# A change to a kernel

A Trainium2 kernel in raw Bass. Each change is traced through the code before it is run; then its result is given, and at the end why.

## The inputs

From the reference program:

~~~python
D_MODEL = 2048
BATCH = 1
SEQ = 256
DEPTH = 2
PLE_DIM = 256
POOL_EXPAND = 2
E_POOL = POOL_EXPAND * D_MODEL
POOL_WINDOWS = (2, 4, 8, 16)
N_POOL_GROUPS = len(POOL_WINDOWS)
G_POOL = E_POOL // N_POOL_GROUPS
N_HEADS = D_MODEL // 128
Q_RANK = 512
KV_RANK = 512
NOPE_DIM = 128
ROPE_DIM = 64
V_DIM = 128
QK_DIM = NOPE_DIM + ROPE_DIM
E_MLA = N_HEADS * V_DIM
ROPE_THETA = 10000.0
Q_BLOCK = 128
SM_SCALE = QK_DIM ** -0.5
NEG_INF = -1e30
EPS = 1e-6
N_POOL_LAYERS = (DEPTH + 1) // 2
N_MLA_LAYERS = DEPTH // 2
MLA_IN_DIM = Q_RANK + KV_RANK + ROPE_DIM + E_MLA
DEPTH_2 = 1
MEM_LEN = 256
HEAD_DIM = 64
A_WIDTH = 3 * D_MODEL // 8
A_HEADS = A_WIDTH // HEAD_DIM
A_PATTERNS = ((128, 1), (512, 4), (2048, 16))
B_WIDTH = D_MODEL // 4
B_HEADS = B_WIDTH // HEAD_DIM
BLOCK_Q = 128
C_HEADS = 4
C_VW = 3 * D_MODEL // 8
C_DV = C_VW // C_HEADS
C_DK = C_DV // 2
C_KW = C_HEADS * C_DK
C_GATE_RANK = 16
C_GATE_TAU = 16.0
C_CHUNK = 64
MIX_WIDTH = A_WIDTH + B_WIDTH + C_VW
def setup_inputs(seed=0):
    out = dict(first_inputs(seed))
    for name, value in second_inputs(seed + 1).items():
        if name != "x":
            out[name + "_2"] = value
    return out
def setup_inputs(seed=0):
    import zlib
    import numpy as np
    out = dict(_drawn_inputs(seed))
    spreads = {}
    factors = {'pool_scale': 2.949,
     'mla_q_norm': 4.87,
     'mla_kv_norm': 3.716,
     'ple_norm': 8.0,
     'mem_norm_2': 8.0,
     'f_bias_2': 64.0,
     'c_gate_b_2': 7.554,
     'c_norm_2': 5.779,
     'norm_cross_2': 8.0,
     'conv_b_2': 38.233,
     'norm_ffn_2': 8.0}
    for name, (base, spread) in spreads.items():
        noise = np.random.default_rng([zlib.crc32(name.encode()), seed]).standard_normal(out[name].shape)
        drawn = base * np.exp(spread * noise) if base else spread * noise
        out[name] = __import__('jax').numpy.asarray(drawn.astype(out[name].dtype))
    for name, factor in factors.items():
        out[name] = (out[name] * factor).astype(out[name].dtype)
    return out
~~~

## The kernel

This version passes the check below. Parts that the changes do not touch are left out, as marked.

~~~python
import math
from collections import defaultdict
from contextlib import ExitStack, contextmanager
import numpy as np
import concourse.bass as bass
from concourse import mybir
F32, F32R, I32 = mybir.dt.float32, mybir.dt.float32r, mybir.dt.int32
ACT = mybir.ActivationFunctionType
ALU = mybir.AluOpType
AXX = mybir.AxisListType.X
D = 2048
T = 256
KT = D // 128
NCH = D // 512
# ... lines 15 to 31 left out
D_FF = 5504
FKT = D_FF // 128
BUCKETS, MAX_DIST = 32, 2048
# ... lines 35 to 43 left out
assert Z_FL == 8 * ZW and 12 * ZW <= Z_W - 16
# ... lines 45 to 54 stand in the diff
HEAD_UNITS = {c: UNITS_END["uq"] + sum(8 if kind == "gate" else 2 for kind, _ in HEAD_CHUNKS[:n + 1]) for n, c in enumerate(HEAD_CHUNKS)}
STEP_UNITS = [3, 3] + [2, 3] * 6 + [0] * 4
# ... lines 57 to 73 left out
    for _, name, row in GAINS:
# ... lines 75 to 85 left out
def shape_constants():
# ... lines 87 to 95 left out
    half = BUCKETS // 2
# ... lines 97 to 118 left out
class Tally:
    def __init__(self):
        self.n, self.reg, self.per = defaultdict(int), None, {}
    def at(self, name, k=0):
        v = self.n.get(name, 0) + k
        return self.reg * self.per[name] + v if self.reg is not None and self.per.get(name) else v
    def add(self, name, k=1):
        self.n[name] = self.n.get(name, 0) + k
    @contextmanager
    def loop(self, reg, turns, **per):
        begin = dict(self.n)
        self.reg, self.per = reg, per
        yield
        got = {k: v - begin.get(k, 0) for k, v in self.n.items() if v != begin.get(k, 0)}
        assert got == {k: v for k, v in per.items() if v}, f"loop counts {got}, said {per}"
        for k, v in got.items():
# ... lines 135 to 148 stand in the diff
    sems = {}
    def S(name):
        if name not in sems:
            sems[name] = ctx.enter_context(nc.semaphore(name))
        return sems[name]
    base = (nc.sbuf_base + 63) // 64 * 64
    limit = nc.sbuf_usable_end
    def at(name, off, shape, dt=F32):
        size = int(np.prod(shape[1:])) * 4
        assert base + off + size <= limit, (name, base + off + size - limit)
        return nc.alloc_sbuf_tensor_at(name, shape, dt, offset=base + off)[:]
    pos = [0]
    def fixed(name, shape, dt=F32):
# ... lines 162 to 164 left out
    raw = fixed("raw", [128, RAW, 1024])
    w_hi = fixed("w_hi", [128, RING, 1024], F32R)
    w_lo = fixed("w_lo", [128, RING, 1024], F32R)
# ... lines 168 to 171 left out
    junk = fixed("junk", [128, 512])
    sums = fixed("square_sums", [128, 16, 2, 4])
    ms = fixed("mean_square", [128, 16, 2])
    rt = fixed("root", [128, 16, 2])
    rstd = fixed("rstd", [128, 16, 2])
# ... lines 177 to 179 left out
    def arena(name, off, shape, dt=F32):
        return at(name, A0 + off, shape, dt)
# ... lines 182 to 202 left out
    pgain = arena("post_gain", 98304, [128, D])
    sig = arena("ple_gate", 106496, [128, 2, 2, 512])
    pfeat = arena("ple_features", 116736, [128, 2, T])
# ... lines 206 to 293 left out
    fy = arena("ffn_y", 32768, [128, FKT, T])
# ... lines 295 to 298 left out
    diag, fones = junk[:, 0:256].rearrange("p (t n) -> p t n", n=128), junk[:, 256:384]
# ... lines 300 to 306 stand in the diff
    def TB(b):
        return ps[:, 4 + b, :]
# ... lines 309 to 324 left out
    w_up, w_down = weights(a["w_up_2"][0]), weights(a["w_down_2"][0])
# ... lines 326 to 328 left out
    X_PIECES = [0, 2, 4, 8, 12, 16]
# ... lines 330 to 334 left out
    def products(eng, linear, more=0):
        eng.wait_ge(S("w_used"), UNITS_END[linear] + RING + more)
# ... lines 337 to 353 left out
    def chunk_out(eng, linear, c, of=4):
        n = CHUNKS_END[linear] - of + c
        eng.wait_ge(S(f"mm_free{n % 2}"), n // 2 + 2)
# ... lines 357 to 364 left out
    block = ctx.enter_context(nc.Block())
    @block.sync
    def _(sp):
# ... lines 368 to 377 left out
        def chunk(w, nkt, col, width=512):
            for kts in units_of(nkt, width):
                unit(w[:, kts[0]:kts[-1] + 1, bass.ds(col, width)], kts, width)
        def load(dst, src, sem):
            sp.dma_start(dst, src).then_inc(S(sem), 16)
# ... lines 383 to 410 left out
        with sp.Fori(0, 2) as g, t.loop(g, 2, unit=32):
# ... lines 412 to 426 left out
        for kind, c in HEAD_CHUNKS:
# ... lines 428 to 446 left out
        with sp.Fori(0, 10) as g, t.loop(g, 10, unit=16):
            chunk(w_up, KT, g * 512 + D_FF)
# ... lines 449 to 461 stand in the diff
        t = Tally()
        pe.sem_inc(S("w_used"), RING)
# ... lines 464 to 469 left out
        def to_bank(src, f0, tiles=2):
# ... lines 471 to 476 left out
        def xpose(src, nkt, ready=None):
# ... lines 478 to 481 left out
        def last_banks(n):
            total = t.n["bank"]
            def ready(k):
                if k % 2 == 0:
# ... lines 486 to 501 stand in the diff
                    if ready:
                        ready(k)
                    wh = w_hi[:, slot, n * width:(n + 1) * width]
                    wl = w_lo[:, slot, n * width:(n + 1) * width]
                    for tt in range(2):
                        tok = slice(tt * 128, tt * 128 + 128)
                        dst = MM(s, tt)[:, 0:width]
                        pe.matmul(dst, xhi[:, k, tok], wh, start=k == units[0][0], stop=False)
                        pe.matmul(dst, xhi[:, k, tok], wl, start=False, stop=False)
                        last = pe.matmul(dst, xlo[:, k, tok], wh, start=False, stop=k == units[-1][-1])
                last.then_inc(S("w_used"), 1)
                t.add("unit")
# ... lines 514 to 539 stand in the diff
                pass
        def feature_units(xs, nkt, banks, width=512, ready=None, first=True, halved=False):
            s = t.n.get("chunk", 0) % 2 if first else 1 - t.n.get("chunk", 0) % 2
            pe.wait_ge(S(f"mm_free{s}"), t.at(f"set{s}", 1))
            units = units_of(nkt, width)
            for kts in units:
                slot = t.n.get("unit", 0) % RING
                if not halved or kts[0]:
                    pe.wait_ge(S("w_lo"), t.at("unit", RAW + 1))
                for n, k in enumerate(kts):
# ... lines 550 to 552 left out
                    if halved and k == 1:
                        pe.wait_ge(S("w_lo"), t.at("unit", RAW + 1))
                    if ready:
                        ready(k)
                    for j in range(width // 128):
                        cols = slice(n * width + j * 128, n * width + j * 128 + 128)
# ... lines 559 to 569 left out
        def feature_pairs(xhi, xlo, nkt, width=512, ready=None):
            for _ in pair_units(xhi, xlo, nkt, width, ready):
                pass
        def pair_units(xhi, xlo, nkt, width=512, ready=None):
            s = t.n.get("chunk", 0) % 2
            pe.wait_ge(S(f"mm_free{s}"), t.at(f"set{s}", 1))
            units = units_of(nkt, width)
            for kts in units:
                slot = t.n.get("unit", 0) % RING
                pe.wait_ge(S("w_lo"), t.at("unit", RAW + 1))
                for n, k in enumerate(kts):
                    if ready:
                        ready(k)
                    for j in range(width // 128):
                        cols = slice(n * width + j * 128, n * width + j * 128 + 128)
# ... lines 585 to 595 left out
        def first_chunk(src, source_ready=None, width=512, banks_ready=None, run=chunk, early=0):
# ... lines 597 to 623 left out
        def linear(src, source_ready=None, banks_ready=None, early=0, last=None):
# ... lines 625 to 627 left out
        def columns(xhi=xh, xlo=xl, nkt=KT, turns=2, ready=None, width=512):
# ... lines 629 to 631 left out
        def split_ready(name, before=0):
            return lambda k: pe.wait_ge(S(name), before + k // 2 + 1) if k % 2 == 0 else None
        ready = lambda k: pe.wait_ge(S("x_split"), k // 2 + 1) if k % 2 == 0 and k else None
# ... lines 635 to 658 left out
        def pool_group(pooled, first=False):
# ... lines 660 to 669 left out
        for _ in range(10):
            pe.matmul(ps[:, 7, 0:128], onesq, onesq, start=True, stop=True)
        pool_group(pooled_ready(1), True)
        with pe.Fori(0, WB - 1) as g, t.loop(g, WB - 1, unit=UNITS_POOL, chunk=6, set0=3, set1=3):
            pool_group(pooled_ready(g * 2 + 3))
        pe.wait_ge(S("ident_in"), 16)
# ... lines 676 to 682 stand in the diff
                    if n == 0:
                        pooled = CHUNKS_END["pool"] - 1
                        pe.wait_ge(S(f"mm_free{pooled % 2}"), pooled // 2 + 2)
# ... lines 686 to 699 left out
        chunk(qlh, qll, 4, ready=q_banks[0])
# ... lines 701 to 707 left out
        for tt in range(2):
            last = pe.transpose(TB(b)[0:64, tt * 128:tt * 128 + 128], kpe[:, tt, :], ident)
        last.then_inc(S("t_full"), 1)
        for _ in range(3):
# ... lines 712 to 748 left out
        def mla_heads():
            S_BANK, P_BANK, O_BANK = (TB((t.n["bank"] + b) % 4) for b in range(1, 4))
# ... lines 751 to 785 left out
        for _ in out_units:
            pass
        for _ in range(NCH - 1):
# ... lines 789 to 796 left out
        chunk(xh, xl, KT, ready=keys_ready)
# ... lines 798 to 805 left out
        for u, _ in enumerate(z_units([8])):
# ... lines 807 to 812 left out
        for u, _ in enumerate(z_units([9])):
# ... lines 814 to 844 left out
        for u, _ in enumerate(z_units([10])):
# ... lines 846 to 869 left out
        for u, _ in enumerate(z_units([2])):
# ... lines 871 to 885 left out
        for _ in z_units([3]):
# ... lines 887 to 1010 left out
        chunk(xh, xl, KT, ready=key_turns)
        chunk(xh, xl, KT, ready=early_turns(h, lambda g: chunk_out(pe, "out2", g // 2), 6))
        first_chunk(h, lambda g: chunk_out(pe, "out2", g // 2), early=6)
        def cross_heads():
            values = chunk_units(xmh, xml, KT, ready=split_ready("mem_split", KT // 2))
            T_BANK, S_BANK, P_BANK, O_BANK = TB(0), (TB(1), TB(2)), (TB(3), TB(0)), (TB(1), TB(2))
# ... lines 1017 to 1076 left out
        for units in first_two:
            next(units)
        for units in first_two:
# ... lines 1080 to 1082 left out
        for u, _ in enumerate(chunk_units(xh[:, 12:16], xl[:, 12:16], 4)):
# ... lines 1084 to 1097 left out
        feature_chunk(xhl, KT, 1, ready=rstd_row)
        pe.wait_ge(S("ffn_row_read"), 1)
        with pe.Fori(0, 9) as g, t.loop(g, 9, unit=16, chunk=2, set0=1, set1=1):
            feature_chunk(xhl, KT, 0)
# ... lines 1102 to 1113 stand in the diff
        def hi(k):
            for _ in range(k):
                u = t.n.get("unit", 0)
                if t.reg is not None or u < TOTAL_UNITS:
                    slot = u % RAW
# ... lines 1119 to 1126 stand in the diff
            s = t.n.get("chunk", 0) % 2
            t.add("chunk")
            act.wait_ge(S("w_used"), t.at("unit", RING - LEAD))
            return s
        def skip(units):
            hi(units)
            t.add("chunk")
        def xpose_hi(dst, nkt, g0=None):
            for g in range(nkt // 2):
# ... lines 1136 to 1139 left out
                else:
                    for k in range(2):
                        last = act.activation(dst[:, 2 * g + k, :], bank[:, k * 256:k * 256 + 256], ACT.Copy,
                                              scale=gain[:, g0 + 2 * g + k:g0 + 2 * g + k + 1])
                last.then_inc(S("x_hi"), 1)
                t.add("bank")
        def square(src, dst, scale=1.0, width=512):
            if t.n.get("junk"):
                act.wait_ge(S("junk_written"), t.at("junk"))
# ... lines 1149 to 1198 left out
        def read_out(s, dst, func=ACT.Copy, scale=None, width=512):
# ... lines 1200 to 1210 left out
        def split_hi(dst, src, g, g0, gains=gain):
# ... lines 1212 to 1241 left out
        def lo_part_out(banks, dst=part, nt=4):
# ... lines 1243 to 1253 left out
        def y_hi(n):
            k = slice(Y_PIECES[n], Y_PIECES[n + 1])
            act.activation(yh[:, k, :], y32[:, k, :], ACT.Copy).then_inc(S("y_hi"), 1)
# ... lines 1257 to 1311 left out
        def layer_end(n, slot, next_groups):
            root(slot)
            for c in range(NCH):
                if c:
                    s = chunk(1)
                else:
                    s = t.n["chunk"] % 2
                    t.add("chunk")
                    act.wait_ge(S("w_used"), t.at("unit", RING - LEAD + 1))
# ... lines 1321 to 1326 left out
            for c in range(NCH):
                s = first_chunk(GAIN[f"ple{n}"], h, slot + 1, early=2) if c == 0 else chunk(8) if c < 3 else chunk_with(next_groups)
# ... lines 1329 to 1335 stand in the diff
        for c in range(NCH):
# ... lines 1337 to 1346 left out
        for tt in range(2):
            last = latent(s, tt, 0, MIN_W, 0, 4, 0)
        last.then_inc(S(f"mm_free{s}"), 1)
        s = chunk(8)
        more = Q_RANK - MIN_W
        for tt in range(2):
            latent(s, tt, 0, more, MIN_W, 4, 1)
            last = latent(s, tt, more, MIN_W, Q_RANK, 5, 0)
        last.then_inc(S(f"mm_free{s}"), 1)
# ... lines 1356 to 1361 left out
        for tt in range(2):
# ... lines 1363 to 1365 left out
        for tt in range(2):
# ... lines 1367 to 1617 left out
        def cross_heads():
            S_BANK, P_BANK, O_BANK = (TB(1), TB(2)), (TB(3), TB(0)), (TB(1), TB(2))
# ... lines 1620 to 1671 left out
        with act.Fori(0, 9) as g, t.loop(g, 9, unit=16, chunk=2, conv=1, part=2):
# ... lines 1673 to 1678 left out
        def square_out(c):
# ... lines 1680 to 1688 stand in the diff
            hi(2)
        hi(1)
# ... lines 1691 to 1713 stand in the diff
            act.wait_ge(S("last_added"), tt + 1)
            square(h[:, tt, 1536:2048], sums[:, 12, tt, 3:4])
            act.wait_ge(S("junk_written"), t.at("junk"))
            act.sem_inc(S("last_sums"), 1)
            act.wait_ge(S("last_mean_square"), tt + 1)
            act.activation(rt[:, 12, tt:tt + 1], ms[:, 12, tt:tt + 1], ACT.Sqrt).then_inc(S("last_root"), 1)
# ... lines 1720 to 1726 stand in the diff
        t = Tally()
        dve.sem_inc(S("w_lo"), RAW)
        for name in ("mm_free0", "mm_free1", "t_free0", "t_free1", "t_free2", "t_free3"):
            dve.sem_inc(S(name), 1)
        dve.sem_inc(S("gated"), 2)
        dve.sem_inc(S("part_free"), 1)
        dve.sem_inc(S("at_done"), 4)
        dve.sem_inc(S("at_PTE"), 4)
# ... lines 1735 to 1738 left out
        def lo(k):
            for _ in range(k):
# ... lines 1741 to 1748 stand in the diff
            lo(units)
            s = t.n.get("chunk", 0) % 2
            t.add("chunk")
            dve.wait_ge(S("w_used"), t.at("unit", RING - LEAD))
            return s
        def skip(units):
            lo(units)
            t.add("chunk")
        def xpose_lo(dst, hi_part, nkt, g0=None):
# ... lines 1758 to 1788 left out
        def first_chunk(g0=None, slot=None, between=None, features=None, sem=None, early=0, begun=0):
            ahead = 0 if begun else 2
# ... lines 1791 to 1805 left out
        def mean(slot, width, cols=NCH):
# ... lines 1807 to 1812 left out
        def norm(slot, width=D):
# ... lines 1814 to 1816 left out
        def split_lo(dst, hi_part, src, g, g0, sem, gains=gain):
# ... lines 1818 to 1823 left out
        def step(ins):
            ins.then_inc(S("dve_chain"), 1)
            t.add("chain")
        def stepped():
            dve.wait_ge(S("dve_chain"), t.at("chain"))
# ... lines 1829 to 1921 left out
        def y_lo(n):
            k = slice(Y_PIECES[n], Y_PIECES[n + 1])
            dve.wait_ge(S("y_hi"), n + 1)
            dve.tensor_tensor(yl[:, k, :], y32[:, k, :], yh[:, k, :].bitcast(F32), ALU.subtract).then_inc(S("y_lo"), 1)
# ... lines 1926 to 1998 left out
        def layer_end(n, slot, mixer, *next_groups):
# ... lines 2000 to 2002 left out
            def update(c):
                cols = slice(c * 512, c * 512 + 512)
                if n + c == 0:
                    dve.wait_ge(S("h_in"), 32)
                dve.wait_ge(S("post_gained"), 4 * n + c + 1)
# ... lines 2008 to 2014 stand in the diff
            for c in range(2):
                skip(1)
# ... lines 2017 to 2022 left out
            for c in range(NCH):
# ... lines 2024 to 2029 left out
                dve.wait_ge(S("w_used"), t.at("unit", RING - LEAD))
                k = t.n["chunk"] - 1
                dve.wait_ge(S(f"mm_free{k % 2}"), k // 2 + 2)
# ... lines 2033 to 2039 left out
        def add_gated(c):
            for tt in range(2):
                hc = h[:, tt, c * 512:(c + 1) * 512]
# ... lines 2043 to 2091 left out
        for tt in range(2):
# ... lines 2093 to 2107 left out
            dve.tensor_tensor(xl[:, k, :], TB(t.n["bank"] % 4).rearrange("p (k n) -> p k n", n=T), xh[:, k, :].bitcast(F32), ALU.subtract)\
               .then_inc(S("out_pair"), 1)
            t.add("xh")
        def mla_heads():
            S_BANK, O_BANK = (TB((t.n["bank"] + b) % 4) for b in (1, 3))
# ... lines 2113 to 2296 left out
        def hybrid_heads():
            T_BANK, S_BANK, O_BANK = TB(0), TB(1), TB(3)
# ... lines 2299 to 2344 left out
        def add_chunk(s, col):
            for tt in range(2):
                hc = h[:, tt, bass.ds(col, 512)]
                last = dve.tensor_tensor(hc, hc, MM(s, tt), ALU.add)
            last.then_inc(S(f"mm_free{s}"), 1)
# ... lines 2350 to 2359 left out
        def cross_heads():
            S_BANK, O_BANK = (TB(1), TB(2)), (TB(1), TB(2))
# ... lines 2362 to 2406 left out
        for tt in range(2):
# ... lines 2408 to 2418 left out
        def conv(nt, tile):
# ... lines 2420 to 2433 left out
            dve.sem_inc(S("conv_done"), 1)
# ... lines 2435 to 2438 left out
        def up_sum(dst, banks, nt):
# ... lines 2440 to 2444 left out
            dve.sem_inc(S(f"mm_free{s}"), 1)
        def gate_sum(nt):
            up_sum(fgr, 0, nt)
            dve.sem_inc(S("part_free"), 1)
        def y_out(nt, tile):
            dve.tensor_tensor(fy[:, bass.ds(tile, nt), :], fcv[:, 0:nt, :], fpart[:, 0:nt, :], ALU.mult).then_inc(S("y_pairs"), 1)
            t.add("pair")
            dve.wait_ge(S("y_pairs"), t.at("pair"))
# ... lines 2453 to 2459 stand in the diff
        silu_by_rstd(4)
# ... lines 2461 to 2466 left out
        with dve.Fori(0, 8) as g, t.loop(g, 8, unit=16, chunk=2, chain=7, conv=1, pair=1, part=2):
# ... lines 2468 to 2489 left out
        y_lo(2)
        lo(2)
        gate_sum(3)
# ... lines 2493 to 2519 stand in the diff
            dve.wait_ge(S("last_root"), tt + 1)
            dve.reciprocal(rstd[:, 12, tt:tt + 1], rt[:, 12, tt:tt + 1]).then_inc(S("last_rstd"), 1)
# ... lines 2522 to 2532 stand in the diff
        t = Tally()
        def load(dst, src, sem):
            pool.dma_start(dst, src).then_inc(S(sem), 16)
        def layer_end(n):
            if n == 0:
# ... lines 2538 to 2545 stand in the diff
                    load(memf, a["mem_features"], "mem_in")
                    load(memt, tokens(a["mem_2"][0]), "mem_in")
                cols = slice(c * 512, c * 512 + 512)
# ... lines 2549 to 2552 left out
        load(edge.rearrange("p w n -> p (w n)"), a["c_edge"].broadcast_to([128, 64]), "edge_in")
        load(gain[:, KT:], a["gain_columns"][:, KT:], "gains_in")
        load(ident, a["c_ident"], "ident_in")
# ... lines 2556 to 2569 stand in the diff
        pool.memset(glt, 1.0).then_inc(S("ones_set"), 1)
        load(relone, a["c_rel"], "rel_tables")
# ... lines 2572 to 2586 left out
        for tt in range(2):
# ... lines 2588 to 2597 left out
        pool.wait_ge(S("mix_T"), len(OUT_ORDER) + 1)
        load(memf2, a["mem_features"], "mem_again")
# ... lines 2600 to 2610 stand in the diff
        "mla_w_uq", "mla_w_ukv", "mla_w_out", "ple_w_gate", "ple_w_proj", "mem_2",
# ... lines 2612 to 2627 left out
~~~

## The check

Each version is built for the chip and then run in the instruction-level simulator with its race detector on. The run must end, and the outputs must be finite and agree with the reference within bounds. A version can fail by a data race, a semaphore race, a deadlock, NaN or inf, wrong values, a read of memory that it has not written, or a refusal by the build. The simulator fills memory that was never written with NaN and refuses most reads of bytes that still belong to an earlier tile.

## Change 1, to the kernel above

~~~diff
--- before.py
+++ after.py
@@ -45,10 +45,38 @@
 RAW, RING, LEAD = 8, 4, 3
 LINEARS = [("pool", 160, 24), ("pool_out", 64, 4), ("proj0", 4, 4), ("gate0", 32, 4), ("mla_in", 24, 3), ("uq", 12, 6),
            ("heads", 48, 12), ("mla_out", 32, 4), ("proj1", 4, 4), ("gate1", 32, 4), ("ckv", 8, 1), ("z", 104, 13),
-           ("out2", 32, 4), ("cq", 8, 1), ("cv", 8, 1), ("co", 8, 4), ("up", 176, 22), ("down", 96, 4)]
+           ("out2", 32, 4), ("cq", 8, 1), ("cv", 8, 1), ("co", 8, 4), ("up", 176, 22), ("down", 90, 4)]
 UNITS_END = {n: sum(u for _, u, _ in LINEARS[:k + 1]) for k, (n, _, _) in enumerate(LINEARS)}
 CHUNKS_END = {n: sum(c for _, _, c in LINEARS[:k + 1]) for k, (n, _, _) in enumerate(LINEARS)}
 TOTAL_UNITS = UNITS_END["down"]
+QUADS = [24, 28, 32]
+DOWN_WHOLE = [tuple(range(k, min(k + 2, 43))) for k in (*range(0, 24, 2), 36, 38, 40, 42)]
+DOWN_ENDING = DOWN_WHOLE[:13] + [(k,) for k in range(38, 43)]
+PLAIN = [[("plain", c, kts) for kts in (DOWN_ENDING if c == NCH - 1 else DOWN_WHOLE)] for c in range(NCH)]
+QUAD = [("quad", n, QUADS[n]) for n in range(3)]
+DOWN = [PLAIN[0][:11] + QUAD[:1] + PLAIN[1][:6] + QUAD[1:2] + PLAIN[1][6:12] + QUAD[2:] + PLAIN[1][12:] + PLAIN[0][11:],
+        PLAIN[2][:6] + QUAD[:1] + PLAIN[2][6:13] + QUAD[1:2] + PLAIN[3][:6] + QUAD[2:] + PLAIN[2][13:] + PLAIN[3][6:]]
+def down_tables():
+    loads, released = [], list(range(UNITS_END["up"]))
+    products, quads_end, plain_end = UNITS_END["up"], [], {}
+    for p, steps in enumerate(DOWN):
+        for kind, c, kts in steps:
+            if kind == "plain":
+                loads.append((kts, c))
+                released.append(products)
+                products += 1
+                plain_end[c] = products
+            else:
+                j1, j2 = (kts, kts + 1), (kts + 2, kts + 3)
+                loads += [(j1, 2 * p), (j1, 2 * p + 1), (j2, 2 * p + 1), (j2, 2 * p)]
+                released += [products + 3, products + 3, products + 5, products + 6]
+                products += 7
+                last_quad = products
+        quads_end.append(last_quad)
+    return loads, released, products, quads_end, plain_end
+DOWN_LOADS, RELEASED, TOTAL_PRODUCTS, QUADS_END, PLAIN_END = down_tables()
+assert len(DOWN_LOADS) == TOTAL_UNITS - UNITS_END["up"]
+Y_ORDER = [0, 1, 2, 5, 3, 4]
 HEAD_CHUNKS = [("gate", 3), ("k", 0), ("v", 0), ("k", 1), ("gate", 4), ("v", 1), ("k", 2), ("gate", 5), ("v", 2),
                ("k", 3), ("v", 3), ("gate", 6)]
 BEFORE_HEADS = 3
@@ -135,14 +163,8 @@
             self.n[k] = begin.get(k, 0) + turns * v
         self.reg, self.per = None, {}
 def units_of(nkt, width=512):
-    if nkt == FKT:
-        return [(2 * u, 2 * u + 1) for u in range(19)] + [(k,) for k in range(38, 43)]
     per = 1024 // width if width < 256 else 2
     return [tuple(range(k, min(k + per, nkt))) for k in range(0, nkt, per)]
-def unit_columns(u, reg):
-    tiles = units_of(FKT)
-    single = reg is None and u >= UNITS_END["up"] and len(tiles[(u - UNITS_END["up"]) % len(tiles)]) == 1
-    return slice(0, 512 if single else 1024)
 def build(nc, a, out):
     ctx = ExitStack()
     ctx.enter_context(nc.allow_non_contiguous_dma(reason="narrow weight columns, vectors"))
@@ -300,7 +322,19 @@
     fyl = arena("ffn_y_lo", 32768, [128, FKT, T], F32R)
     fyh = arena("ffn_y_hi", 76800, [128, FKT, T], F32R)
     fgain = arena("final_gain", 0, [128, D])
-    fout = arena("final_out", 8192, [128, 2, D])
+    fsum = arena("ffn_y_sums", 8192, [128, 3, 3, 2, 128])
+    fsl = arena("ffn_y_sums_lo", 8192, [128, 3, 3, 2, 128], F32R)
+    fsh = arena("ffn_y_sums_hi", 17408, [128, 3, 3, 2, 128], F32R)
+    dsum = arena("down_sum", 120832, [128, 512])
+    y_s3, y_s2, y_s4 = (fsum[:, n] for n in range(3))
+    def y_blocks(j, tt):
+        return fy[:, QUADS[0]:QUADS[0] + 12, tt * 128:tt * 128 + 128].rearrange("p (q j k) n -> p q j k n", q=3, j=2)[:, :, j]
+    def down_set(c):
+        return (CHUNKS_END["up"] + c) % 2
+    def down_bank(c, tt):
+        return ps[:, 4 * (c // 2) + 2 * down_set(c) + tt, :]
+    def quad_banks(p):
+        return [ps[:, 4 * (1 - p) + n, :] for n in range(4)]
     ps = ctx.enter_context(nc.psum_tensor("ps", [128, 8, 512], F32))[:]
     def MM(s, tt):
         return ps[:, 2 * s + tt, :]
@@ -449,13 +483,17 @@
             chunk(w_up, KT, g * 512)
         chunk(w_up, KT, 5120 + D_FF, 384)
         chunk(w_up, KT, 5120, 384)
-        for c in range(NCH):
-            chunk(w_down, FKT, c * 512)
+        for kts, c in DOWN_LOADS:
+            u = t.n["unit"]
+            sp.wait_ge(S("w_lo"), RAW + RELEASED[u - RAW] + 1)
+            sp.dma_start(raw[:, u % RAW, 0:512 * len(kts)].rearrange("p (k n) -> p k n", n=512),
+                         w_down[:, kts[0]:kts[-1] + 1, c * 512:c * 512 + 512]).then_inc(S(f"raw_full{u % RAW}"), 16)
+            t.add("unit")
         assert t.n["unit"] == TOTAL_UNITS, t.n
         for tt in range(2):
             for n, (kind, c0) in enumerate(OUT_PIECES):
                 sp.wait_ge(S(f"final_{kind}_out"), 2 * tt + n // 2 + 1)
-                load(out[0, tt * 128:(tt + 1) * 128, c0:c0 + 512], fout[:, tt, c0:c0 + 512], "out_done")
+                load(out[0, tt * 128:(tt + 1) * 128, c0:c0 + 512], h[:, tt, c0:c0 + 512], "out_done")
         sp.wait_ge(S("out_done"), 16 * 2 * len(OUT_PIECES))
     @block.tensor
     def _(pe):
@@ -486,16 +524,16 @@
                     g = total - n + k // 2
                     pe.wait_ge(S(f"t_free{g % 4}"), g // 4 + 2)
             return ready
-        def chunk(xhi, xlo, nkt, width=512, ready=None, half=None):
-            for _ in chunk_units(xhi, xlo, nkt, width, ready, half=half):
+        def chunk(xhi, xlo, nkt, width=512, ready=None):
+            for _ in chunk_units(xhi, xlo, nkt, width, ready):
                 pass
-        def chunk_units(xhi, xlo, nkt, width=512, ready=None, order=None, first=True, half=None):
+        def chunk_units(xhi, xlo, nkt, width=512, ready=None, order=None, first=True):
             s = t.n.get("chunk", 0) % 2 if first else 1 - t.n["chunk"] % 2
             pe.wait_ge(S(f"mm_free{s}"), t.at(f"set{s}", 1))
             units = units_of(nkt, width)
             if order:
                 units = [units[g] for g in order]
-            for kts in units[:-RING] if half else units:
+            for kts in units:
                 slot = t.n.get("unit", 0) % RING
                 pe.wait_ge(S("w_lo"), t.at("unit", RAW + 1))
                 for n, k in enumerate(kts):
@@ -514,26 +552,6 @@
                 if kts is units[-1]:
                     t.add("chunk")
                     t.add(f"set{s}")
-                yield
-            if half:
-                for tt in range(2):
-                    tok = slice(tt * 128, tt * 128 + 128)
-                    dst = MM(s, tt)[:, 0:width]
-                    for m, (k,) in enumerate(units[-RING:]):
-                        slot = (t.n["unit"] + m) % RING
-                        wh, wl = w_hi[:, slot, 0:width], w_lo[:, slot, 0:width]
-                        if tt == 0:
-                            pe.wait_ge(S("w_lo"), t.at("unit", RAW + 1 + m))
-                        pe.matmul(dst, xhi[:, k, tok], wh, start=False, stop=False)
-                        pe.matmul(dst, xhi[:, k, tok], wl, start=False, stop=False)
-                        last = pe.matmul(dst, xlo[:, k, tok], wh, start=False, stop=k == units[-1][-1])
-                        if tt == 0 and k == units[-1][-1]:
-                            last.then_inc(S(half), 1)
-                        if tt == 1:
-                            last.then_inc(S("w_used"), 1)
-                t.add("unit", RING)
-                t.add("chunk")
-                t.add(f"set{s}")
                 yield
         def feature_chunk(xs, nkt, banks, width=512, ready=None):
             for _ in feature_units(xs, nkt, banks, width, ready):
@@ -676,7 +694,7 @@
         ready_ple = split_ready("p_split")
         columns(yh, yl, 32, ready=lambda k: pe.wait_ge(S("y_lo"), Y_PIECES.index(k) + 1) if k in Y_PIECES else None)
         def layer_end(n, ready_ple, last):
-            updated = lambda g: pe.wait_ge(S(f"h_post{n}"), g // 2 + 1)
+            updated = lambda g: pe.wait_ge(S("h_post"), 4 * n + g // 2 + 1)
             for c in range(NCH):
                 chunk(ph, pl, 2, ready=ready_ple if c == 0 else None)
                 if c == 2:
@@ -1102,12 +1120,89 @@
             feature_chunk(xhl, KT, 1)
         feature_chunk(xhl, KT, 0, 384)
         feature_chunk(xhl, KT, 1, 384)
-        def y_ready(k):
-            if k % 8 == 0:
-                pe.wait_ge(S("fy_lo"), k // 8 + 1)
-        for c in range(NCH):
-            chunk(fyh, fyl, FKT, ready=None if c else y_ready, half="down_half" if c == NCH - 1 else None)
-        assert t.n["unit"] == TOTAL_UNITS and t.n["chunk"] == CHUNKS_END["down"], t.n
+        t.add("product", t.n["unit"])
+        def weight_slot(ahead=0):
+            slot = (t.n["product"] + ahead) % RING
+            pe.wait_ge(S("w_lo"), RAW + t.n["product"] + ahead + 1)
+            return w_hi[:, slot], w_lo[:, slot]
+        def times(dst, yh_, yl_, wh, wl, first, final):
+            pe.matmul(dst, yh_, wh, start=first, stop=False)
+            pe.matmul(dst, yh_, wl, start=False, stop=False)
+            return pe.matmul(dst, yl_, wh, start=False, stop=final)
+        def down_pair(p):
+            begun, quads = set(), 0
+            def begins(bank):
+                new = bank not in begun
+                begun.add(bank)
+                return new
+            def y_ready(k):
+                if p == 0 and ("y", k // 8) not in begun:
+                    begun.add(("y", k // 8))
+                    pe.wait_ge(S("fy_lo"), Y_ORDER.index(k // 8) + 1)
+            def plain(c, kts):
+                y_ready(kts[0])
+                wh, wl = weight_slot()
+                for n, k in enumerate(kts):
+                    cols = slice(n * 512, n * 512 + 512)
+                    for tt in range(2):
+                        tok = slice(tt * 128, tt * 128 + 128)
+                        last = times(down_bank(c, tt), fyh[:, k, tok], fyl[:, k, tok], wh[:, cols], wl[:, cols],
+                                     begins((c, tt)), k == FKT - 1)
+                last.then_inc(S("w_used"), 1)
+                t.add("product")
+            def block(dst, name, yh_, yl_, final=False):
+                wh, wl = weight_slot()
+                for n in range(2):
+                    cols = slice(n * 512, n * 512 + 512)
+                    last = times(dst, yh_[:, n], yl_[:, n], wh[:, cols], wl[:, cols], begins(name) if n == 0 else False, final and n == 1)
+                last.then_inc(S("w_used"), 1)
+                t.add("product")
+            def quad(q, k, final):
+                e1, e5, e6, e7 = quad_banks(p)
+                c = 2 * p
+                y1, y2 = slice(k, k + 2), slice(k + 2, k + 4)
+                t0, t1 = slice(0, 128), slice(128, 256)
+                block(e1, "e1", fyh[:, y1, t0], fyl[:, y1, t0], final)
+                block(down_bank(c + 1, 0), (c + 1, 0), fsh[:, 2, q], fsl[:, 2, q])
+                block(e5, "e5", fyh[:, y1, t1], fyl[:, y1, t1], final)
+                block(e7, "e7", fsh[:, 0, q], fsl[:, 0, q], final)
+                block(down_bank(c, 0), (c, 0), fyh[:, y2, t0], fyl[:, y2, t0])
+                block(e6, "e6", fsh[:, 1, q], fsl[:, 1, q], final)
+                block(down_bank(c, 1), (c, 1), fyh[:, y2, t1], fyl[:, y2, t1])
+            def ending(c):
+                for tt in range(2):
+                    tok = slice(tt * 128, tt * 128 + 128)
+                    for m, k in enumerate(range(FKT - RING, FKT)):
+                        wh, wl = weight_slot(m) if tt == 0 else (w_hi[:, (t.n["product"] + m) % RING], w_lo[:, (t.n["product"] + m) % RING])
+                        last = times(down_bank(c, tt), fyh[:, k, tok], fyl[:, k, tok], wh[:, 0:512], wl[:, 0:512], False, k == FKT - 1)
+                        if tt == 0 and k == FKT - 1:
+                            last.then_inc(S("down_half"), 1)
+                        if tt == 1:
+                            last.then_inc(S("w_used"), 1)
+                t.add("product", RING)
+            if p == 0:
+                s = down_set(0)
+                pe.wait_ge(S(f"mm_free{s}"), t.at(f"set{s}", 1))
+            else:
+                pe.wait_ge(S("quads_read"), 1)
+            for kind, c, kts in DOWN[p] if p == 0 else DOWN[p][:-RING]:
+                if kind == "plain":
+                    plain(c, kts)
+                else:
+                    if c == 0:
+                        for s in range(2):
+                            pe.wait_ge(S(f"mm_free{s}"), t.at(f"set{s}", 1))
+                        if p == 0:
+                            pe.wait_ge(S("fy_lo"), len(Y_ORDER) + 1)
+                    quad(c, kts, c == len(QUADS) - 1)
+            if p == 1:
+                ending(NCH - 1)
+            t.add("chunk", 2)
+            t.add("set0")
+            t.add("set1")
+        for p in range(2):
+            down_pair(p)
+        assert t.n["product"] == TOTAL_PRODUCTS and t.n["chunk"] == CHUNKS_END["down"], t.n
     @block.scalar
     def _(act):
         t = Tally()
@@ -1119,8 +1214,7 @@
                     full = 16 * (u // RAW + 1)
                     act.wait_ge(S(f"raw_full{slot}"), t.reg * (t.per["unit"] * 16 // RAW) + full if t.reg is not None else full)
                     act.wait_ge(S("w_used"), t.at("unit", 1))
-                    cols = unit_columns(u, t.reg)
-                    act.activation(w_hi[:, u % RING, cols], raw[:, slot, cols], ACT.Copy).then_inc(S("w_hi"), 1)
+                    act.activation(w_hi[:, u % RING, :], raw[:, slot, :], ACT.Copy).then_inc(S("w_hi"), 1)
                 t.add("unit")
         def chunk(units):
             hi(units)
@@ -1329,7 +1423,7 @@
                 act.wait_ge(S("gated"), 4 * n + c + 1)
                 read_out(s, lambda tt: sig[:, c % 2, tt, :], ACT.Sigmoid, scale=slot + 1)
         def split_p(n):
-            act.wait_ge(S(f"ple_in{n}"), 16)
+            act.wait_ge(S("ple_in"), 16 * (n + 1))
             act.activation(ph, pfeat, ACT.Copy).then_inc(S("x_hi"), 1)
         act.wait_ge(S("gains_in"), 16)
         split_p(0)
@@ -1680,9 +1774,14 @@
             chunk_out(act, "down", c)
             for tt in range(2):
                 square(h[:, tt, c * 512:(c + 1) * 512], sums[:, 12, tt, c:c + 1])
+            act.wait_ge(S("junk_written"), t.at("junk"))
+            act.sem_inc(S("squared_out"), 1)
         def y_hi(n):
             k = slice(8 * n, min(8 * n + 8, FKT))
-            act.wait_ge(S("y_pairs"), 2 * n + 2 if n < 4 else 11)
+            if n in (3, 4):
+                act.wait_ge(S("y_pairs"), 15)
+            else:
+                act.wait_ge(S("y_pairs"), 2 * n + 2 if n < 4 else 11)
             act.activation(fyh[:, k, :], fy[:, k, :], ACT.Copy).then_inc(S("fy_hi"), 1)
         for n in range(2):
             y_hi(n)
@@ -1691,23 +1790,61 @@
         silu_conv(4)
         hi(3)
         lo_part_out(1, fpart)
-        for n in range(2, 4):
-            y_hi(n)
-            hi(2)
-        hi(4)
+        y_hi(2)
+        hi(8)
         lo_part_out(0, fpart[:, 0:3, :], 3)
         hi(5)
         silu_conv(3)
         hi(3)
         lo_part_out(1, fpart[:, 0:3, :], 3)
         hi(2)
-        y_hi(4)
+        y_hi(5)
         hi(1)
-        y_hi(5)
-        for c in range(NCH):
-            skip(len(units_of(FKT)) - (0 if c else 3))
-            if c:
-                square_out(c - 1)
+        t.add("product", t.n["unit"])
+        def product_hi(src):
+            p = t.n["product"]
+            act.wait_ge(S("w_used"), p + 1)
+            cols = src.shape[-1]
+            act.activation(w_hi[:, p % RING, 0:cols], src, ACT.Copy).then_inc(S("w_hi"), 1)
+            t.add("product")
+        def loaded(n, cols=1024):
+            u = t.n["unit"] + n
+            act.wait_ge(S(f"raw_full{u % RAW}"), 16 * (u // RAW + 1))
+            return raw[:, u % RAW, 0:cols]
+        def summed(n, k):
+            act.wait_ge(S("w_sums"), t.n["w_sums"] + k)
+            return raw[:, (t.n["unit"] + n) % RAW, :]
+        def down_hi(kind, kts):
+            if kind == "plain":
+                product_hi(loaded(0, 512 * len(kts)))
+                t.add("unit")
+            else:
+                product_hi(loaded(0))
+                product_hi(loaded(2))
+                product_hi(summed(0, 1))
+                product_hi(summed(1, 2))
+                product_hi(loaded(3))
+                product_hi(summed(2, 3))
+                product_hi(summed(3, 4))
+                t.add("unit", 4)
+                t.add("w_sums", 4)
+        for n, (kind, _, kts) in enumerate(DOWN[0]):
+            if n >= 3:
+                down_hi(kind, kts)
+            if n == 5:
+                y_hi(3)
+            if n == 6:
+                y_hi(4)
+            if n == 7:
+                act.activation(fsh, fsum, ACT.Copy).then_inc(S("fy_hi"), 1)
+        for n, (kind, _, kts) in enumerate(DOWN[1]):
+            down_hi(kind, kts)
+            if n == 8:
+                square_out(1)
+            if n == 9:
+                square_out(0)
+            if n == 33:
+                square_out(2)
         act.activation(rt[:, 13, :], ms[:, 11, :], ACT.Sqrt)
         act.wait_ge(S("final_gained"), NCH - 1)
         for tt in range(2):
@@ -1720,7 +1857,7 @@
             act.wait_ge(S("last_rstd"), tt + 1)
             for kind, c0 in OUT_PIECES:
                 if kind == "gained":
-                    act.activation(fout[:, tt, c0:c0 + 512], fout[:, tt, c0:c0 + 512], ACT.Copy, scale=rstd[:, 12, tt:tt + 1])\
+                    act.activation(h[:, tt, c0:c0 + 512], h[:, tt, c0:c0 + 512], ACT.Copy, scale=rstd[:, 12, tt:tt + 1])\
                        .then_inc(S("final_gained_out"), 1)
     @block.vector
     def _(dve):
@@ -1741,8 +1878,7 @@
                 u = t.n.get("unit", 0)
                 if t.reg is not None or u < TOTAL_UNITS:
                     dve.wait_ge(S("w_hi"), t.at("unit", 1))
-                    cols = unit_columns(u, t.reg)
-                    dve.tensor_tensor(w_lo[:, u % RING, cols], raw[:, u % RAW, cols], w_hi[:, u % RING, cols].bitcast(F32), ALU.subtract)\
+                    dve.tensor_tensor(w_lo[:, u % RING, :], raw[:, u % RAW, :], w_hi[:, u % RING, :].bitcast(F32), ALU.subtract)\
                        .then_inc(S("w_lo"), 1)
                 t.add("unit")
         def chunk(units):
@@ -2008,7 +2144,7 @@
                 for tt in range(2):
                     last = dve.scalar_tensor_tensor(h[:, tt, cols], outt[:, tt, cols], rstd[:, slot, tt:tt + 1], h[:, tt, cols],
                                                     ALU.mult, ALU.add)
-                last.then_inc(S(f"h_post{n}"), 1)
+                last.then_inc(S("h_post"), 1)
             update(0)
             skip(1)
             update(1)
@@ -2453,7 +2589,7 @@
             dve.sem_inc(S("part_free"), 1)
         def y_lo(n):
             k = slice(8 * n, min(8 * n + 8, FKT))
-            dve.wait_ge(S("fy_hi"), n + 1)
+            dve.wait_ge(S("fy_hi"), Y_ORDER.index(n) + 1)
             dve.tensor_tensor(fyl[:, k, :], fy[:, k, :], fyh[:, k, :].bitcast(F32), ALU.subtract).then_inc(S("fy_lo"), 1)
         conv(4, 0)
         lo(1)
@@ -2493,27 +2629,116 @@
         lo(1)
         conv(3, 40)
         lo(2)
-        y_lo(3)
         silu_by_rstd(3)
         lo(2)
         up_sum(fpart, 1, 3)
         y_out(3, 40)
         lo(2)
-        y_lo(4)
+        y_lo(5)
         lo(1)
-        y_lo(5)
-        for c in range(NCH - 1):
-            add_chunk(chunk(len(units_of(FKT)) - (0 if c else 3)), c * 512)
-        lo(len(units_of(FKT)))
-        cols, s = slice(1536, 2048), t.n["chunk"] % 2
+        t.add("product", t.n["unit"])
+        def product_lo(src):
+            p = t.n["product"]
+            cols = src.shape[-1]
+            dve.wait_ge(S("w_hi"), p + 1)
+            dve.tensor_tensor(w_lo[:, p % RING, 0:cols], src, w_hi[:, p % RING, 0:cols].bitcast(F32), ALU.subtract).then_inc(S("w_lo"), 1)
+            t.add("product")
+        def quad_lo():
+            u = t.n["unit"]
+            b11, b12, b22, b21 = (raw[:, (u + n) % RAW, :] for n in range(4))
+            product_lo(b11)
+            dve.wait_ge(S(f"raw_full{(u + 1) % RAW}"), 16 * ((u + 1) // RAW + 1))
+            dve.tensor_tensor(b11, b12, b11, ALU.subtract).then_inc(S("w_sums"), 1)
+            product_lo(b22)
+            dve.tensor_tensor(b12, b22, b12, ALU.subtract).then_inc(S("w_sums"), 1)
+            product_lo(b11)
+            dve.tensor_tensor(b22, b22, b11, ALU.subtract).then_inc(S("w_sums"), 1)
+            product_lo(b12)
+            product_lo(b21)
+            dve.wait_ge(S("w_sums"), t.n["w_sums"] + 3)
+            dve.tensor_tensor(b21, b21, b22, ALU.subtract).then_inc(S("w_sums"), 1)
+            product_lo(b22)
+            product_lo(b21)
+            t.add("unit", 4)
+            t.add("w_sums", 4)
+        def down_lo(kind, kts):
+            if kind == "plain":
+                product_lo(raw[:, t.n["unit"] % RAW, 0:512 * len(kts)])
+                t.add("unit")
+            else:
+                quad_lo()
+        def y_sums(n):
+            if n == 0:
+                products(dve, "up")
+                dve.tensor_tensor(y_s3, y_blocks(0, 0), y_blocks(0, 1), ALU.subtract).then_inc(S("y_pairs"), 1)
+                dve.tensor_tensor(y_blocks(0, 1), y_blocks(0, 1), y_blocks(1, 1), ALU.add).then_inc(S("y_pairs"), 1)
+            else:
+                dve.wait_ge(S("y_pairs"), 13)
+                dve.tensor_tensor(y_s2, y_blocks(0, 1), y_blocks(0, 0), ALU.subtract).then_inc(S("y_pairs"), 1)
+                dve.wait_ge(S("y_pairs"), 14)
+                dve.tensor_tensor(y_s4, y_blocks(1, 0), y_s2, ALU.subtract).then_inc(S("y_pairs"), 1)
+        def quads_out(p, n):
+            e1, e5, e6, e7 = quad_banks(p)
+            h1, h2 = ([h[:, tt, c * 512:c * 512 + 512] for c in (2 * p, 2 * p + 1)] for tt in range(2))
+            if n == 0:
+                dve.wait_ge(S("w_used"), RING + QUADS_END[p])
+                step(dve.tensor_copy(dsum, e1))
+                dve.tensor_tensor(h1[0], h1[0], e1, ALU.add)
+                stepped()
+                step(dve.tensor_tensor(dsum, dsum, e6, ALU.add))
+            elif n == 1:
+                stepped()
+                step(dve.tensor_tensor(h2[0], h2[0], dsum, ALU.add))
+                step(dve.tensor_tensor(dsum, dsum, e5, ALU.add))
+            elif n == 2:
+                stepped()
+                dve.tensor_tensor(h1[1], h1[1], dsum, ALU.add)
+                step(dve.tensor_tensor(h2[1], h2[1], dsum, ALU.add))
+            else:
+                stepped()
+                dve.tensor_tensor(h2[0], h2[0], e7, ALU.add)
+                dve.tensor_tensor(h2[1], h2[1], e7, ALU.add).then_inc(S("quads_read"), 1)
+        def down_out(c):
+            dve.wait_ge(S("quads_read"), c // 2 + 1)
+            dve.wait_ge(S("w_used"), RING + PLAIN_END[c])
+            for tt in range(2):
+                hc = h[:, tt, c * 512:c * 512 + 512]
+                last = dve.tensor_tensor(hc, hc, down_bank(c, tt), ALU.add)
+            last.then_inc(S(f"mm_free{down_set(c)}"), 1)
+        for n, (kind, _, kts) in enumerate(DOWN[0]):
+            if n >= 3:
+                down_lo(kind, kts)
+            if n in (3, 4):
+                y_sums(n - 3)
+            if n == 5:
+                y_lo(3)
+            if n == 6:
+                y_lo(4)
+            if n == 7:
+                dve.wait_ge(S("fy_hi"), len(Y_ORDER) + 1)
+                dve.tensor_tensor(fsl, fsum, fsh.bitcast(F32), ALU.subtract).then_inc(S("fy_lo"), 1)
+            if 29 <= n <= 32:
+                quads_out(0, n - 29)
+            if n == 33:
+                down_out(1)
+        for n, (kind, _, kts) in enumerate(DOWN[1]):
+            down_lo(kind, kts)
+            if n == 3:
+                down_out(0)
+            if 25 <= n <= 28:
+                quads_out(1, n - 25)
+            if n == 30:
+                down_out(2)
+        t.add("chunk", 3)
+        cols = slice(1536, 2048)
         dve.wait_ge(S("final_gain_in"), 16)
         dve.wait_ge(S("final_gained"), NCH - 1)
         for tt in range(2):
             if tt == 0:
                 dve.wait_ge(S("down_half"), 1)
             else:
-                products(dve, "down")
-            dve.tensor_tensor(h[:, tt, cols], h[:, tt, cols], MM(s, tt), ALU.add).then_inc(S("last_added"), 1)
+                dve.wait_ge(S("w_used"), RING + TOTAL_PRODUCTS)
+            dve.tensor_tensor(h[:, tt, cols], h[:, tt, cols], down_bank(NCH - 1, tt), ALU.add).then_inc(S("last_added"), 1)
             dve.wait_ge(S("last_sums"), tt + 1)
             link(dve.reduce_sum(ms[:, 12, tt:tt + 1], sums[:, 12, tt:tt + 1, :], AXX))
             dve.tensor_scalar(ms[:, 12, tt:tt + 1], ms[:, 12, tt:tt + 1], 1.0 / D, EPS, ALU.mult, ALU.add).then_inc(S("last_mean_square"), 1)
@@ -2522,11 +2747,11 @@
             dve.wait_ge(S("last_rstd"), tt + 1)
             for kind, c0 in OUT_PIECES:
                 if kind == "added":
-                    dst = fout[:, tt, c0:c0 + 512]
+                    dst = h[:, tt, c0:c0 + 512]
                     if c0 < 1536:
                         last = dve.tensor_scalar(dst, dst, rstd[:, 12, tt:tt + 1], None, ALU.mult)
                     else:
-                        last = dve.scalar_tensor_tensor(dst, h[:, tt, cols], rstd[:, 12, tt:tt + 1], fgain[:, cols], ALU.mult, ALU.mult)
+                        last = dve.scalar_tensor_tensor(dst, dst, rstd[:, 12, tt:tt + 1], fgain[:, cols], ALU.mult, ALU.mult)
                     last.then_inc(S("final_added_out"), 1)
     @block.gpsimd
     def _(pool):
@@ -2538,8 +2763,8 @@
                 products(pool, "pool", 8)
             else:
                 heads_done(pool, "a")
-            load(pgain, a["post_norm"][n:n + 1, :].broadcast_to([128, D]), f"post_gain_in{n}")
-            pool.wait_ge(S(f"post_gain_in{n}"), 16)
+            load(pgain, a["post_norm"][n:n + 1, :].broadcast_to([128, D]), "post_gain_in")
+            pool.wait_ge(S("post_gain_in"), 16 * (n + 1))
             for c in range(NCH):
                 chunk_out(pool, ("pool_out", "mla_out")[n], c)
                 if n == 1 and c == 0:
@@ -2556,14 +2781,14 @@
         load(causal, a["c_causal"], "causal_in")
         load(posi, a["positions"].rearrange("o (t p) -> p (o t)", p=128), "pos_in")
         load(freqs, a["c_freq"].broadcast_to([128, 32]), "pos_in")
-        load(pfeat, a["p_features"][0], "ple_in0")
+        load(pfeat, a["p_features"][0], "ple_in")
         pool.wait_ge(S("x_squared"), 1)
         for tt in range(2):
             load(h[:, tt, :], a["x"][0, tt * 128:(tt + 1) * 128, :], "h_in")
         layer_end(0)
         products(pool, "proj0")
         heads_done(pool, "a")
-        load(pfeat, a["p_features"][1], "ple_in1")
+        load(pfeat, a["p_features"][1], "ple_in")
         layer_end(1)
         gated(pool, 1)
         pool.memset(reltab, 1.0).then_inc(S("ones_set"), 1)
@@ -2600,11 +2825,11 @@
         products(pool, "up")
         load(fgain, a["norm_final_2"].unsqueeze(0).broadcast_to([128, D]), "final_gain_in")
         pool.wait_ge(S("final_gain_in"), 16)
-        for c in range(NCH - 1):
-            chunk_out(pool, "down", c)
+        for n, c in enumerate((1, 0, 2)):
+            pool.wait_ge(S("squared_out"), n + 1)
             cols = slice(c * 512, c * 512 + 512)
             for tt in range(2):
-                last = pool.tensor_tensor(fout[:, tt, cols], h[:, tt, cols], fgain[:, cols], ALU.mult)
+                last = pool.tensor_tensor(h[:, tt, cols], h[:, tt, cols], fgain[:, cols], ALU.mult)
             last.then_inc(S("final_gained"), 1)
     ctx.close()
 _INS = ["x", "positions", "post_norm", "pool_w_in", "pool_w_group", "pool_w_out", "mla_w_in",
~~~

### Trace

1. The diff, in order.
- Tables: "down" drops from 96 to 90 units; DOWN, DOWN_LOADS, RELEASED, QUADS_END, PLAIN_END, Y_ORDER are added; `unit_columns` and the FKT case of `units_of` go.
- Memory: `fout` goes; `fsum`/`fsl` at 8192, `fsh` at 17408, `dsum` at 120832; `down_bank` and `quad_banks` over the 8 banks.
- SP: down loads by table, waits on `w_lo`; outputs leave from `h`.
- PE: `half` path removed; `down_pair` added; `h_post` merged.
- ACT: `product_hi`, `summed`, new `y_hi` order, `squared_out`; `ple_in` merged.
- DVE: `quad_lo`, `y_sums`, `quads_out`, `down_out`.
- Pool: in-place gain on `h` in order 1, 0, 2; `post_gain_in` merged.

2. Tables. DOWN_WHOLE has 12+4=16 entries and DOWN_ENDING 13+5=18, so 66 plain loads, plus 6 quads of 4 = 24: 90, as the assert asks. DOWN[0] has 35 steps: quads at 11, 18, 25, plain 1 ending at 29, plain 0 at 30..34. DOWN[1] has 37: quads at 6, 14, 21, plain 2 ending at 24, plain 3 at 15..20 and 25..36. UNITS_END["up"] = 756 and CHUNKS_END["up"] = 115.

3. Is the algebra right? With A11=y1,t0, A12=y2,t0, A21=y1,t1, A22=y2,t1, `y_sums` gives S3=A11-A21, S1=A21+A22 (over A21), S2=S1-A11, S4=A12-S2. `quad_lo` gives T1=B12-B11, T3=B22-B12, T2=B22-T1, and B21-T2. PE products: A11·B11→e1, S4·B22→C12, S1·T1→e5, S3·T3→e7, A12·B21→C11, S2·T2→e6, A22·(B21-T2)→C21. `quads_out`: C11+=e1; dsum=e1+e6 goes to C21; dsum+e5 goes to C12 and C22; e7 goes to C21 and C22. These are the Winograd sums, each complete. S2, S3, S4 sit at `fsum` 1, 0, 2, and the blocks read `fsh` 1, 0, 2.

4. Weight order. ACT: loaded 0, loaded 2, T1, T3, loaded 3, T2, T4. DVE: b11, b22, b11, b12, b21, b22, b21. These match the PE blocks one for one.
- T1 overwrites b11 after `product_lo(b11)` has waited for `w_hi`, so ACT has read it; b12 is guarded by the `raw_full` wait.
- `product_lo` of T1 waits for the ACT product that waited `w_sums`, which closes the same-engine read-after-write. T2 reads T1 after that same wait; T4 waits `w_sums`+3 explicitly.
- T3 reads b22 landed, via `w_hi` of product 1.

5. Does SP overwrite a raw slot too early? The T1 slot is last read by `tensor_tensor(b22, b22, b11, ...)`, before product 3's subtract; release is +3. T3: product 3, release +3. T2: read by T4 and product 5, release +5. b21: product 6, release +6. VectorE is strict FIFO per the Trainium skill's PSUM page, so a later instruction's increment covers these reads. For u=756, RELEASED[748]=748 gives w_lo ≥ 757, the old value u+1. No early overwrite.

6. Split ring. ACT's hi calls before the table loop: the old 2+2+4 became 8, the others keep their counts; DVE's lo counts are unchanged. Three down units are thus already split, all 1024 wide, and both loops begin at n=3 with product 759. `w_used` ≥ p+1 with 4 initial credits means product p-4 is consumed. PE starts from product 756. Narrow products write and read columns 0:512 only.

7. y readiness. `y_pairs` reaches 11 from `y_out`, each followed by its own wait; then 12, 13 from `y_sums(0)`, 14, 15 from `y_sums(1)`, with waits at 13 and 14 for the dependent reads. ACT waits 15 before y_hi(3) and y_hi(4). `fy_hi` order is 0,1,2,5,3,4,sums; `y_lo` waits index+1, and 7 before `fsl`. `fsl` overlays `fsum` exactly, element for element, after ACT read it. `y_lo(3)` overwrites `fy` only at n=5, after both sums. PE waits 1, 2, 3 for k below 24 and 7 at the first quad.

8. Hang? ACT at n=5 needs DVE at n=4, which needs `w_used` to show "up" finished; PE's plain steps 0..7 need only `fy_lo` 1. At step 11 PE needs 7, given at n=7. Closes.

9. Banks. `down_set` is 1,0,1,0: chunks 0 and 1 use 2,3 and 0,1; pair-0 quads use 4..7; chunks 2 and 3 use 6,7 and 4,5; pair-1 quads use 0..3. The first plain waits mm_free1 as the old chunk 0 did; the first quad waits both before touching 4..7 and 0. Pair 1 waits `quads_read` 1, from DVE step 32, before 6,7; its first quad waits both mm_free counts, given at DVE steps 33 and 3. DVE reads 4..7 while PE writes 0..3, then 0,1 against 2,3; 2,3 against 6,7; later 0..3 against 6,7 and then 4,5, and 6,7 against 4,5. Disjoint at each step. `begins` starts each bank once per pair; (1,0) starts in a quad, and its later plain accumulates.

10. Output counts. `quads_out(0)` at n=29 waits for the quad at 25, already split. PLAIN_END[1] is step 29, PLAIN_END[0] step 34, PLAIN_END[2] step 24, all after that pair's last quad or with no later write. `square_out` waits: c=1 is chunk 116, mm_free0 ≥ 60; c=0 is 115, mm_free1 ≥ 59; c=2 is 117, mm_free1 ≥ 60. `down_out` gives exactly these, in order. The read-after-write dependencies on dsum go through `stepped()`; the unchained h1 writes are covered by the later `quads_read` wait.

11. In-place `h`. Pool multiplies a column only after ACT's squares completed (`junk_written` wait, then `squared_out`), and DVE and ACT rescale only after `final_gained` 3. Columns 1536..2047 are overwritten after `last_sums` and `last_rstd`. The ending does k=39..42, leaving 38 plain; `down_half` marks bank 4 while PE continues in bank 5.

12. Merged semaphores. The second `ple_in` load comes after products(pool, "proj0"), which needs ACT's split, hence its first wait; `post_gain_in` is waited by its own issuer; `h_post` counts 4 per layer. Three new semaphores are added, and the merges save three. A left-out waiter on an old name cannot be seen.

13. Space and operands. `fsum` ends at 8192+9216=17408, `fsh` at 26624, `fyh` at 76800+44032=120832, where `dsum` starts, ending at 122880. Who else uses 24576..26624 or `dsum` is left out; `products(dve, "up")` and the y_pairs chain order the sums after the up phase. `y_blocks` has three free dims, 3×2×128; the operand encoding keeps partitions apart from its step pairs, so three fit. `fsh` and `fsum` are passed with four free dims but contiguous, so mergeable; whether the builder folds them is not shown. No instruction has two PSUM inputs, and Pool touches SBUF only.

14. No fault is found. The riskiest access is the in-place weight sums in `raw` against the SP reload, closed by `released += [products + 3, products + 3, products + 5, products + 6]`. What remains is the folding of the four-dim operands and unseen buffers near `dsum`. The forecast is a pass.

Verdict before the run: it passes the check (chance of passing: 80 in 100).

### Result

The version deadlocked.

~~~text
DeadlockException: Deadlock detected!
simulate(): machine quiescent with 8 timeline(s) still parked — deadlock:
  The program has branches, so an instruction said to be still to come may never run.
  Core 0: ACT is stuck at I-16074 (EventSemaphore, just before kernel.py:1808): raw_full6 (Sem113) is 1680 and must be >= 1696. Everything found on this core that adds to it has run; SP I-2287 (DMACopy, kernel.py:489) is the last in program order.
  Core 0: DVE is stuck at I-19505 (TensorTensor, kernel.py:2644): w_hi (Sem192) is 864 and must be >= 865. ACT I-16075 (Activation, kernel.py:1808) would add 1, but comes 1 instruction after I-16074, where ACT is stuck; 2 more instructions would add to it.
  Core 0: SP is stuck at I-2303 (DMACopy, kernel.py:416): final_gained_out (Sem117) is 0 and must be >= 1. ACT I-16092 (Activation, kernel.py:1860) would add 1, but comes 12 instructions after I-16074, where ACT is stuck; 3 more instructions would add to it.
  Core 0: PE is stuck at I-19654 (EventSemaphore, just after kernel.py:1131): barrier_Pool_Activation_PE_DVE_SP_release (Sem97) is 0 and must be >= 1. PL I-19661 (EventSemaphore) would add 4, but comes 1 instruction after I-19660, where PL is stuck.
  Core 0: PL is stuck at I-19660 (EventSemaphore, just after kernel.py:2832): barrier_Pool_Activation_PE_DVE_SP_gather (Sem96) is 1 and must be >= 4. SP I-19657 (Drain, just after kernel.py:416) would add 1, but comes 9 instructions aft
~~~

## Trying a fix

ACT waits for `raw_full6` 1696 = 16·(846//8+1), hence unit 846; the last unit is 845. DVE wants `w_hi` 865, but `TOTAL_PRODUCTS` is 756+66+42 = 864. ACT's line reports two adders beyond I-16075: three excess products. `if n >= 3:` sets off the overrun, since six down units are already split. The kernel before the change shows this: `chunk(len(units_of(FKT)) - (0 if c else 3))` added 21, then waited at `RING - LEAD`. Releasing chunk 0 at 780 needs the count 783, hence a start of 762, and the change keeps the `hi` and `lo` totals. Steps 3..5 are therefore repeated and quads meet the wrong units. Both engines must start at step 6. Dropping earlier splits instead would disturb the unchanged lead.

~~~diff
--- before.py
+++ after.py
@@ -1830,5 +1830,5 @@
                 t.add("w_sums", 4)
         for n, (kind, _, kts) in enumerate(DOWN[0]):
-            if n >= 3:
+            if n >= 6:
                 down_hi(kind, kts)
             if n == 5:
@@ -2707,5 +2707,5 @@
             last.then_inc(S(f"mm_free{down_set(c)}"), 1)
         for n, (kind, _, kts) in enumerate(DOWN[0]):
-            if n >= 3:
+            if n >= 6:
                 down_lo(kind, kts)
             if n in (3, 4):
~~~

Starting at product 762, 102 remaining products end at 864 and 84 remaining units end at 846, and every quad meets its own four loads. The sums at n=3 and 4 still run before ACT's `y_hi(3)`, and PE needs only `fy_lo` 1 and 2 for the steps that these splits wait on. The remaining risk is a hidden race in the sums, the four-dim operands or left-out users of the new buffers; the failed run reached the end, which speaks against a build refusal. Chance of passing: 88 in 100.

The patched version passed the check.

The pass confirms that both engines enter the table at step 6. The edit cures the fault and gives up no part of the change; the patched version was not run on a chip. One reading was wrong: "ACT's line reports two adders beyond I-16075". That report, "2 more instructions would add to it", stands in DVE's line. An entry-count assert before each table loop would guard the 6, which no printed line checks.

## Why change 1 failed

A table walk that resumes a run-ahead counter must start at the step which that counter has reached. The old waits at `RING - LEAD` fixed the lead, and the guard `u < TOTAL_UNITS` in `hi` and `lo` cut off any surplus; the table loops have neither. A chip would hang on the same unsatisfiable wait, by the code's arithmetic. Before that, quads split from units three places off would give wrong values (not run).

The trace in hindsight. Step 6 went wrong: "Three down units are thus already split" and "both loops begin at n=3 with product 759". It compared the `hi` and `lo` counts before and after, found them equal, and wrote 3, the figure in the diff's own `n >= 3` and the old `- (0 if c else 3)`, without deriving it. Equal totals do not say how far ahead either count is.

The removed DVE line gave the number, once read with the wait in `chunk`. With 4 initial credits, `t.at("unit", RING - LEAD)` means that unit - 3 products are consumed. A start of 759 would have let DVE add chunk 0's bank after 777 products, though the chunk ended at 780. The old kernel passed, so that start was impossible.

Steps 4, 5, 8 and 10 matched ACT and DVE to PE and SP on that false start; "already split" in step 10 rests on it. Their table counts hold, and the patched version makes them apply. Step 8 also has a slip of its own: PE's plain steps 4 to 7 read k = 8 to 15 and so wait for `fy_lo` 2, not 1, as step 7 had it. The first three y splits, the last of them the printed `y_lo(2)`, come before the table loop, so the slip did no harm.

To carry over. When a guarded run-ahead counter is replaced by a table walk, derive the entry index from the lead encoded in the old waits (`RING - LEAD`), then sum each engine's remaining steps against the total loaded, since the old end guard may have hidden the surplus.
